# A change to a kernel

A Trainium2 kernel in raw Bass. Each change is traced through the code before it is run; then its result is given, and at the end why.

## The inputs

From the reference program:

~~~python
D_MODEL = 1024
BATCH = 1
SEQ = 256
DEPTH = 2
DEC_BATCH = 8
DEC_SEQ = 4
PAST_LEN = 1024
PAGE_SIZE = 128
N_EVEN = (DEPTH + 1) // 2
N_ODD = DEPTH // 2
D_FF = 2816
EPS = 1e-6
H_A = 8
DH_A = 64
H_IDX = 16
D_IDX = 64
TOPK_MAX = 256
IDX_Q_BLOCK = 64
H_B = 8
DH_B = 64
R_DECAY = 64
R_AAA = 64
R_GATE = 128
D_B_IN = 3 * H_B * DH_B + R_DECAY + R_AAA + R_GATE
LNX_EPS = 64e-5
H_C = 4
DK_C = 64
DV_C = 128
ROPE_BASE = 10000.0
H_D = 4
DK_D = 64
DV_D = 128
CONV_W = 4
CHUNK = 64
D_AB_IN = 3 * H_A * DH_A + H_IDX * D_IDX + D_IDX + H_IDX + D_B_IN
D_AB_OUT = H_A * DH_A + H_B * DH_B
D_CD_IN = 2 * H_C * DK_C + 2 * H_C * DV_C + 2 * H_D * DK_D + 2 * H_D * DV_D + 2 * H_D
D_CD_OUT = H_C * DV_C + H_D * DV_D
kernel_name = 'hybrid_dsa_rwkv7_retnet_mlstm_step'
F32 = jnp.float32
~~~

The reference program's inputs, by name, type and shape:

~~~text
x_prompt: float32 [1, 256, 1024]
x_sample: float32 [8, 4, 1024]
cache_k: float32 [1, 80, 128, 8, 64]
cache_v: float32 [1, 80, 128, 8, 64]
cache_kidx: float32 [1, 80, 128, 64]
state_rwkv: float32 [1, 8, 8, 64, 64]
state_shift: float32 [1, 8, 1792]
state_ret: float32 [1, 8, 4, 64, 128]
state_mlstm_C: float32 [1, 8, 4, 128, 64]
state_mlstm_n: float32 [1, 8, 4, 64]
state_mlstm_m: float32 [1, 8, 4]
state_conv: float32 [1, 8, 3, 512]
page_table: int32 [8, 8]
norm_g: float32 [2, 6, 1024]
ffn_wg: float32 [2, 2, 1024, 2816]
ffn_wu: float32 [2, 2, 1024, 2816]
ffn_wd: float32 [2, 2, 2816, 1024]
ab_w_in: float32 [1, 1024, 4432]
ab_w_out: float32 [1, 1024, 1024]
kidx_g: float32 [1, 64]
rwkv_mu: float32 [1, 1792]
rwkv_w0: float32 [1, 512]
rwkv_w2: float32 [1, 64, 512]
rwkv_a0: float32 [1, 512]
rwkv_a2: float32 [1, 64, 512]
rwkv_g2: float32 [1, 128, 512]
rwkv_kk: float32 [1, 512]
rwkv_ka: float32 [1, 512]
rwkv_rk: float32 [1, 8, 64]
rwkv_lnx_g: float32 [1, 512]
rwkv_lnx_b: float32 [1, 512]
cd_w_in: float32 [1, 1024, 3080]
cd_w_out: float32 [1, 1024, 1024]
ret_gn: float32 [1, 4, 128]
conv_w: float32 [1, 4, 512]
conv_b: float32 [1, 512]
mlstm_if_b: float32 [1, 2, 4]
mlstm_gn: float32 [1, 4, 128]
~~~

## The kernel

This version passes the check below. Parts that the changes do not touch are left out, as marked.

~~~python
from collections import namedtuple
from contextlib import ExitStack
import numpy as np
import concourse.bass as bass
from concourse import mybir
F32 = mybir.dt.float32
I32 = mybir.dt.int32
ALU = mybir.AluOpType
ACT = mybir.ActivationFunctionType
AX_X = mybir.AxisListType.X
P = 128
D_MODEL, D_FF = 1024, 2816
KT = D_MODEL // P
FT = D_FF // P
TP = 256
NB, TS = 8, 4
NS = NB * TS
NT = TP + NS
# ... lines 19 to 25 left out
class Chip:
    def __init__(self, nc, ctx, ins, outs):
# ... lines 28 to 38 left out
        size = RING * 2 * KT * P * 4
# ... lines 40 to 46 left out
        self.ident = sb("ident", [P, P])
        self.ones = sb("ones", [P, P])
        self.half_ones = sb("half_ones", [P, P])
# ... lines 50 to 71 left out
        psum = ctx.enter_context(nc.psum_tensor("psum", [P, 8, BANK], F32))
        self.banks = [psum[:, i] for i in range(8)]
        self.two_banks = [psum[:, 2 * b:2 * b + 2] for b in range(3)]
    def place(self, name, shape, dt, ctx):
        offset, size = self.top, 4 * int(np.prod(shape[1:]))
# ... lines 77 to 189 left out
class Pre:
# ... lines 191 to 196 left out
    def act_high(self, act, n):
        c = self.c
        act.activation(c.xhi[:, n], c.x[:, n], ACT.Copy, scale=c.gains[:, self.gain, n:n + 1]).then_inc(c.xhi_made, 1)
# ... lines 200 to 226 left out
    def pe(self, pe, bank):
        c = self.c
        pe.wait_ge(c.sq_added, 3 * (self.nth + 1))
        pe.matmul(bank[:, 0:NT], c.ones[:, :], self.sqsum[:, :], start=True, stop=True).then_inc(c.pre_sum, 1)
QT = NT // 4
TILES = ((0, 1), (1, 2), (2, 4), (4, 6), (6, 8))
class Tail:
# ... lines 234 to 277 left out
    def dve(self, dve):
        c = self.c
        dve.wait_ge(c.post_sd, self.done + 1)
        dve.reciprocal(self.rpost[:, :], self.sd[:, :]).then_inc(c.post_inverse, 1)
# ... lines 282 to 372 left out
def ffn_stage(c, f, pre, next_gain, prefetch):
# ... lines 374 to 444 left out
    def scalar(act):
# ... lines 446 to 451 left out
        for n in range(KT):
# ... lines 453 to 456 left out
            act.activation(yg[:, n], c.banks[4 + n % 2][:, 0:NT], ACT.Copy, scale=c.gains[:, gain, n:n + 1]).then_inc(y_done, 1)
        tail.act(act, c.banks[6])
    def vector(dve):
        def scale(u, i=0):
# ... lines 461 to 530 left out
def project_pe(c, pe, z_done, npairs, first, pre):
    def one(u, i=0):
# ... lines 533 to 537 left out
        for half in range(2):
# ... lines 539 to 574 left out
def project_values(c, pe, pair, tile_done, tiles=(0, 1, 2), ks=range(KT)):
    pe.wait_ge(c.pair_split, pair + 2)
    for i in tiles:
        t0, n = TOK[i]
        for k in ks:
            cols = slice(t0, t0 + n)
# ... lines 581 to 585 left out
TOK = ((0, P), (P, P), (TP, NS))
def token_rstd_pe(c, pe, rt_sum):
    for i, (t0, n) in enumerate(TOK):
        mm = pe.matmul(c.banks[7][0:n, i:i + 1], c.rstd[0:1, t0:t0 + n], c.ones[0:1, 0:1], start=True, stop=True)
    mm.then_inc(rt_sum, 1)
CH = 5
L = 64
# ... lines 593 to 600 left out
def recurrence(c, z, ymix, ymix_lo, idx, A, par, zlast, shared, pages, small, out):
    nc = c.nc
    S = {}
# ... lines 604 to 608 left out
        S[n] = c.stage_sem(n + "_rk")
# ... lines 610 to 645 left out
    B = c.banks
# ... lines 647 to 649 left out
    def half(q):
        return slice(q * 64, q * 64 + 64)
# ... lines 652 to 668 left out
    def restricted_keys(pool):
        pool.wait_ge(S["x_out"], N_POWERS)
        for h in range(HP):
            pool.tensor_tensor(BKb[:, h], BKt[:, 4, h].rearrange("p (a n) -> p a n", a=1).to_broadcast([P, NB, P]),
                               bmask.rearrange("p (b a) -> p b a", a=1).to_broadcast([P, NB, P]), ALU.mult).then_inc(S["ub_done"], 1)
# ... lines 674 to 678 left out
    def mixing(pool):
# ... lines 680 to 683 left out
        def step(out_, in0, in1, op):
# ... lines 685 to 732 left out
    def inputs(dve, ln):
# ... lines 734 to 751 left out
        def scaled(slot_of, a):
            for q in range(2):
                for c0, c1, n in ((0, 4, L), (4, 5, NS)):
                    cols = slice(c0 * L, c0 * L + (c1 - c0) * n)
# ... lines 756 to 764 left out
        dve.reciprocal(rows8, rows8).then_inc(S["inverse_done"], 1)
# ... lines 766 to 775 left out
    def chunks(dve, ln):
# ... lines 777 to 857 left out
        for h in range(HP):
            dve.wait_ge(S["mean_sum"], h + 1)
            dve.scalar_tensor_tensor(e2[:, h], B[h][:, 0:NT], -1.0 / 64, yT[:, h], ALU.mult, ALU.add).then_inc(S["yc_done"], 1)
        sample_state(0)
        dve.wait_ge(S["yc_done"], HP)
# ... lines 863 to 867 left out
        dve.reciprocal(rows8, rows8).then_inc(S["inverse_done"], 1)
# ... lines 869 to 893 left out
    def decays(act):
# ... lines 895 to 897 left out
        act.activation(e3, e3, ACT.Exp).then_inc(S["w_done"], 1)
        act.activation(e1, e2, ACT.Exp).then_inc(S["w_done"], 1)
        act.wait_ge(S["w_done"], 2)
        act.activation(e2, e2, ACT.Exp, scale=-1.0).then_inc(S["w_done"], 1)
        act.wait_ge(S["kk_max"], 2)
        act.activation(rows8, rows8, ACT.Sqrt).then_inc(S["root_done"], 1)
    def chunks_out(act):
        for h in range(HP):
            act.wait_ge(S["lora_sum"], 2 * HP + h + 1)
            act.activation(Gt[:, h], free[h][:, 0:NT], ACT.Copy).then_inc(S["lora_out"], 1)
# ... lines 908 to 915 left out
        for c_ in range(CH):
            act.wait_ge(S["act_grp"], CH + c_ + 1)
            act.activation(BKt[:, c_], B[1 + (CH + c_) % 3][:, :].rearrange("p (h l) -> p h l", h=HP), ACT.Copy).then_inc(S["act_out"], 1)
        for c_ in range(CH):
            act.wait_ge(S["dve_grp"], 16 + c_)
            act.activation(AKV[:, c_], B[4 + (15 + c_) % 2][:, 0:256].rearrange("p (h n) -> p h n", h=HP), ACT.Copy).then_inc(S["act_out"], 1)
        n = 0
        for it in range(1, 6):
            src, dst = (it - 1) % 2, it % 2
            for g, (m0, m1) in enumerate(GROUPS[it > 1]):
# ... lines 926 to 928 left out
                act.activation(PW[dst][:, m0:m1], B[g][:, 0:w].rearrange("p (m n) -> p m n", n=L), ACT.Copy).then_inc(S["pw_out"], 1)
                if it < 5:
                    act.wait_ge(S["pwt_sum"], n)
                    act.activation(PWT[dst][:, m0:m1], B[3 + g][:, 0:w].rearrange("p (m n) -> p m n", n=L), ACT.Copy).then_inc(S["pwt_out"], 1)
        for h in range(HP):
            act.activation(e3[:, h], Gt[:, h], ACT.Copy, scale=lng[:, h:h + 1]).then_inc(S["lora_out"], 1)
        act.wait_ge(S["i0_sum"], 1)
        act.activation(I0[:, :, :, :], B[5][:, 0:256].rearrange("p (h a t) -> p h a t", h=HP, a=2), ACT.Copy).then_inc(S["i0_out"], 1)
# ... lines 937 to 941 left out
        def outputs(c_, n, bank):
            act.wait_ge(S["y_sum"], n)
            w = L if c_ < 4 else NS
            act.activation(yT[:, :, c_ * L:c_ * L + w], B[bank][:, 0:HP * w].rearrange("p (h t) -> p h t", h=HP), ACT.Copy).then_inc(S["y_out"], 1)
# ... lines 946 to 959 left out
        for h in range(HP):
            act.wait_ge(S["yc_done"], h + 1)
            act.activation(f2[:, h], e2[:, h], ACT.Square).then_inc(S["yc_sq"], 1)
        act.wait_ge(S["i0_sum"], 2)
        act.activation(rows8, B[6][0:8, 0:NT], ACT.Sqrt, scale=1.0 / 64, bias=c.eps[0:8, 3:4]).then_inc(S["root_done"], 1)
# ... lines 965 to 991 left out
    def value_products(pe):
# ... lines 993 to 999 left out
        for c_ in range(CH):
# ... lines 1001 to 1003 left out
            for q in range(2):
                lo = (1 - q) * 64
                for h in range(HP):
                    mm = pe.matmul(B[1 + c_ % 3][lo:lo + n, h * L:h * L + L], v[:, h, c_ * L:c_ * L + n],
                                   c.ident[:, half(q)], start=True, stop=True)
            mm.then_inc(S["act_grp"], 1)
    def chunk_products(pe):
        pe.wait_ge(S["bk_done"], 1)
        for c_ in range(CH):
            pe.wait_ge(S["act_out"], CH + c_ - 2)
            for h in range(HP):
                mm = pe.transpose(B[1 + (CH + c_) % 3][:, h * P:h * P + P], BK[:, h, c_].rearrange("p a l -> p (a l)"), c.ident[:, :])
# ... lines 1016 to 1050 left out
        for it in range(1, 6):
# ... lines 1052 to 1057 left out
            for g, (m0, m1) in enumerate(groups):
# ... lines 1059 to 1074 left out
            for g, (m0, m1) in enumerate(groups):
# ... lines 1076 to 1089 left out
        for h in range(HP):
            pe.matmul(B[h][:, 0:NT], c.half_ones[:, :], e2[:, h], start=True, stop=True).then_inc(S["kk_sum"], 1)
# ... lines 1092 to 1100 left out
        both = [(h, q) for h in range(HP) for q in range(2)]
# ... lines 1102 to 1118 left out
        def inner(c_, bank, n=L):
# ... lines 1120 to 1135 left out
        for h, q in both:
            mm = pe.matmul(B[4][q * 64:q * 64 + NS, h * L:h * L + L], I0[half(q), h, 0], c.ident[half(q), half(q)], start=True, stop=True)
# ... lines 1138 to 1155 left out
        for h, q in both:
            mm = pe.matmul(B[7][half(q), h * NS:h * NS + NS], c.ident[half(q), half(q)], I0[half(q), h, 1], start=False, stop=True, skip_group_check=True)
# ... lines 1158 to 1166 left out
        for h in range(HP):
            pe.matmul(B[h][:, 0:NT], c.half_ones[:, :], yT[:, h], start=True, stop=True).then_inc(S["mean_sum"], 1)
# ... lines 1169 to 1180 left out
        pe.wait_ge(S["yc_done"], HP)
# ... lines 1182 to 1228 left out
def dsa_stage(c, z, vtok, ymix, ymix_lo, idx, pre, joined):
# ... lines 1230 to 1235 left out
    S = {n: c.stage_sem(n + "_ds") for n in (
        "ki_sq", "ki_sum", "ki_sd", "ki_done", "wi_done", "qi_done", "qz_zero", "qz_done",
        "ip_sum", "ip_rel", "ip_acc", "is_sum", "is_rel", "is_used", "is_out",
        "tp_max", "tp_rep", "mp_done", "q_moved", "ts_max", "ts_rep", "ms_done",
        "sp_sum", "ri_done", "nb_done", "sp_exp", "pn_done", "pt_sum", "pt_out", "op_sum", "op_out",
        "ks_sum", "ks_out", "mb_sum", "mb_done", "ss_nb", "ss_exp", "ss_norm", "st_sum", "st_out", "pv_sum", "pv_out", "kv_used")}
    kv_landed = [c.stage_sem(f"kv_landed{i}") for i in range(6)]
    S["par_loaded"] = idx.par_loaded
    with ExitStack() as ctx:
# ... lines 1245 to 1296 left out
        B = c.banks
        q, k, qz_src, ki = z[:, 0:4], z[:, 4:8], z[:, 8:16], z[:, 30]
        def half(u):
            return slice(u * 64, u * 64 + 64)
        def quarter(s):
            return slice(s * NS, s * NS + NS)
# ... lines 1303 to 1368 left out
        def tensor(pe):
# ... lines 1370 to 1385 left out
            pe.matmul(B[0][:, 0:NT], c.half_ones[:, :], kisq[:, :], start=True, stop=True).then_inc(S["ki_sum"], 1)
            pe.wait_ge(S["par_loaded"], 112)
            for t in range(2):
                pe.matmul(B[1][:, t * 16:t * 16 + 16], z[0:16, 31, t * P:t * P + P], c.ident[0:16, 0:16], start=True, stop=True)
# ... lines 1390 to 1431 left out
            def probs_out(h):
# ... lines 1433 to 1435 left out
                for kt in range(2):
                    for t in range(2):
                        mm = pe.transpose(B[2 + h % 2][:, kt * TP + t * P:kt * TP + t * P + P], pa[:, h % 2, t, kt * P:kt * P + P], c.ident[:, :])
# ... lines 1439 to 1449 left out
            def key_scores(g):
# ... lines 1451 to 1458 left out
                for ch, (c0, w) in enumerate(CHUNKS):
# ... lines 1460 to 1467 left out
            for h in range(8):
# ... lines 1469 to 1475 left out
                for t in range(2):
                    mm = pe.matmul(out[t], c.ident[:, :], mp[:, t], start=False, stop=True, skip_group_check=True)
# ... lines 1478 to 1497 left out
            def weights_transposed(g):
                pe.wait_ge(S["ss_norm"], g + 1)
                for m in range(3):
# ... lines 1501 to 1503 left out
                    for j in range(4 * m, min(4 * m + 4, 9)):
                        w = P if j < 8 else NS
                        mm = pe.transpose(B[m][0:w, (j - 4 * m) * P:(j - 4 * m + 1) * P], sc[:, g, j * P:j * P + w], c.ident[:, :])
                    mm.then_inc(S["st_sum"], 1)
            def heads_transposed(g):
                pe.wait_ge(S["pv_out"], g + 1)
                for h in range(HP):
                    mm = pe.transpose(B[6 * g][:, h * P:h * P + P], pa_flat[:, g, h * P:h * P + P], c.ident[:, :])
                mm.then_inc(S["pv_sum"], 1)
            def sample_values(seqs, js):
                g = seqs[0] // 4
                for j in js:
                    for b in seqs:
                        cols = slice(32 * (b % 4), 32 * (b % 4) + 32)
                        if j < NPG:
                            mm = pe.matmul(B[5 + g][cols, :], pts[:, g, j, cols], page_of(VALUE_SLOTS[b], j), start=(j == 0), stop=False)
                        else:
                            mm = pe.matmul(B[5 + g][cols, :], pts[0:NS, g, 8, cols], vtok[0:NS, 2, :], start=False, stop=True)
# ... lines 1522 to 1546 left out
        def pt_out(act, h):
# ... lines 1548 to 1550 left out
            act.activation(pt[:, h % 2], B[2 + h % 2][:, :].rearrange("p (k n) -> p k n", k=2), ACT.Copy).then_inc(S["pt_out"], 1)
        def scalar(act):
# ... lines 1553 to 1561 left out
            def value_rows(i):
                n = TOK[i][1]
# ... lines 1564 to 1567 left out
                act.activation(vtok[0:n, i], B[4 + i][0:n, :], ACT.Copy, scale=rt[0:n, i:i + 1]).then_inc(v_done, 1)
# ... lines 1569 to 1571 left out
            for i, (t0, n) in enumerate(TOK):
                act.activation(rt[0:n, i:i + 1], B[7][0:n, i:i + 1], ACT.Copy).then_inc(rt_ready, 1)
            act.wait_ge(rt_ready, 3)
            act.wait_ge(S["ki_sum"], 1)
            act.activation(kisd[:, :], B[0][:, 0:NT], ACT.Sqrt, scale=1.0 / 64, bias=c.eps[:, 0:1]).then_inc(S["ki_sd"], 1)
# ... lines 1577 to 1592 left out
            def keys_out(g):
                for ch, (c0, w) in enumerate(CHUNKS):
                    act.wait_ge(S["ks_sum"], 4 * g + 4)
                    act.activation(sc[:, g, c0:c0 + w], B[5 + ch][:, 0:w], ACT.Copy).then_inc(S["ks_out"], 1)
            def norm(h):
                act.wait_ge(S["ri_done"], h + 1)
                for t in range(2):
                    ins = act.activation(pa[:, h % 2, t], pa[:, h % 2, t], ACT.Copy, scale=ri[:, h % 2, t:t + 1])
                ins.then_inc(S["pn_done"], 1)
            for h in range(8):
# ... lines 1603 to 1605 left out
                for t in range(2):
                    ins = act.activation(pa[:, h % 2, t], B[h % 2][:, t * TP:(t + 1) * TP], ACT.Exp, scale=SCALE_A, bias=nb_[:, h % 2, t:t + 1],
# ... lines 1608 to 1617 left out
            for g in range(2):
                act.wait_ge(S["ss_nb"], g + 1)
                act.activation(sc[:, g], sc[:, g], ACT.Exp, scale=SCALE_A, bias=nbs[:, g:g + 1], accum_out=rss[:, g:g + 1]).then_inc(S["ss_exp"], 1)
            def weights_out(g):
                for m in range(3):
                    act.wait_ge(S["st_sum"], 3 * g + m + 1)
                    if m < 2:
                        act.activation(pts[:, g, 4 * m:4 * m + 4], B[m][:, :].rearrange("p (j r) -> p j r", j=4), ACT.Copy).then_inc(S["st_out"], 1)
                    else:
                        act.activation(pts[0:NS, g, 8], B[m][0:NS, 0:P], ACT.Copy).then_inc(S["st_out"], 1)
            def values_out(g):
                act.wait_ge(S["kv_used"], NB + 2 * g + 3)
                act.activation(pa_flat[:, g], B[5 + g][:, :], ACT.Copy).then_inc(S["pv_out"], 1)
# ... lines 1631 to 1637 left out
        def vector(dve):
            def ln(ins):
                c.link(dve, "dve", ins)
# ... lines 1641 to 1643 left out
            ln(dve.reciprocal(kisd[:, :], kisd[:, :]))
# ... lines 1645 to 1647 left out
            dve.tensor_tensor(wsel[:, :, :], wmask[:, :, :], B[1][:, 32:64].rearrange("p (a n) -> p a n", a=1).to_broadcast([P, 4, NS]),
# ... lines 1649 to 1693 left out
            def norm(h):
                bf = h % 2
                dve.wait_ge(S["sp_exp"], h + 1)
                dve.reciprocal(ri[:, bf], rs[:, bf]).then_inc(S["ri_done"], 1)
# ... lines 1698 to 1740 left out
            def select():
                dve.tensor_scalar(n_equal[:, :], n_above[:, :], -1.0, float(KS), ALU.mult, ALU.add)
                ln(dve.tensor_tensor_scan(rank[:, :], c.ones[0:NS, 0:1].to_broadcast([NS, KEYS]), iss[:, :], 0.0, ALU.mult, ALU.add))
# ... lines 1744 to 1766 left out
            def masked(g):
                for ch, (c0, w) in enumerate(CHUNKS):
# ... lines 1769 to 1776 left out
            def divided(g):
                dve.wait_ge(S["ss_exp"], g + 1)
                ln(dve.reciprocal(ris[:, g:g + 1], rss[:, g:g + 1]))
# ... lines 1780 to 1797 left out
ST_COLS = 384
EXT = 3 + TP
class CdParams:
    def __init__(self, c, ctx):
# ... lines 1802 to 1816 left out
        self.sel = sb("sel", [P, 4, P])
# ... lines 1818 to 1826 left out
def cd_stage(c, z, vtok, ymix, ymix_lo, params, pre, out):
# ... lines 1828 to 1834 left out
    S = {n: c.sem(n + "_cm") for n in (
        "n_loaded", "rs_loaded", "c_loaded", "rot_sum", "rope_done", "qdec_done", "ext_pad", "conv_out", "conv_done", "silu_done",
        "gate_x", "gate_ln", "gate_arg", "gate_exp", "s_sum", "s_out", "kt_sum", "kt_out", "y_sum", "y_out", "rp_sum", "rp_out",
        "vb_done", "rn_sum", "rn_out", "gut_sum", "m_sum", "e_arg", "e_exp", "qk_sum", "a_done", "emj_sum", "emj_out", "sq_sum", "qsc_done",
        "wt_sum", "c_kept", "kd_sum", "kd_out", "num_sum", "h_done", "cp_sum", "cp_out", "kb_done", "cn_sum", "cn_out", "n_sum", "n_out",
        "mean_sum", "yc_done", "yc_sq", "var_sum", "var_sd", "var_rows", "var_all", "var_used", "gates_done", "padded")}
    with ExitStack() as ctx:
# ... lines 1842 to 1846 left out
        head_cols, head_rows, sel, selq, rows, m0, bm, convT = p_.head_cols, p_.head_rows, p_.sel, p_.selq, p_.rows, p_.m0, p_.bm, p_.convT
        gn, tap, g4 = par[:, 0:8], par[:, 8:28].rearrange("p (a i) -> p a i", i=5), par[:, 28:30]
        spare = c.ring[:, :].rearrange("p s a k m -> p (s a k m)")
        c0 = c.in_pair_hi("c0_cm", [P, NB, 4, 64], 0)[:, :, :, :]
        rs0 = spare[:, 4096:6144].rearrange("p (b h e) -> p b h e", b=NB, h=2)
        c0t = spare[:, 6144:8192].rearrange("p (b h e) -> p b h e", b=NB, h=2)
        ext = ymix[:, :].rearrange("p k t -> p (k t)")[:, 8 * NT - 4 * 315:8 * NT].rearrange("p (a n) -> p a n", a=4)
        spare2 = c.down[:, :].rearrange("p s k m -> p (s k m)")
        scT = spare2[:, 0:8 * ST_COLS].rearrange("p (h n) -> p h n", h=8)
        E = spare2[:, 8 * ST_COLS:12 * ST_COLS].rearrange("p (h n) -> p h n", h=4)
# ... lines 1857 to 1863 stand in the diff
        clast = sb("clast", [P, 4, 3 * (1 + NB)])
        g_rows = sb("g", [P, 9, NT])
        g, gem_rows = g_rows[0:4], g_rows[:, 7]
        gx, gn_, ge, gb, gu, gM, gsc, gem, gws = (g[:, j] for j in range(9))
        negM_rows = sb("negM", [P, NT])
        negM = negM_rows[0:4]
        sd_rows = (negM_rows[:, :], gem_rows)
        car, mnew = sb("car", [4, NB]), sb("mnew", [4, 1 + NB])
        scs = sb("scs", [NS, 8, NS])
        Es = sb("Es", [NS, 4, NS])
# ... lines 1874 to 1880 stand in the diff
        KB_rows = VB_rows[:, :].rearrange("p a b e -> p (a b e)").rearrange("p (h b d) -> p h b d", h=4, b=NB)
        VB, KB = VB_rows[0:NS], KB_rows[0:NS]
        hN = c.xscratch
        yc, ysq = c.xscratch2, z[:, 0:8]
        rsp = spare2[:, 4608:4864].rearrange("p (h e) -> p h e", h=2)
        csp = spare2[:, 4864:5120].rearrange("p (h d) -> p h d", h=4)
        nsp = spare2[0:1, 5120:5376]
        B = c.banks
        vc, vd = vtok[:, 0:3], vtok[:, 3:6]
        Q, K, GC, OG = z[:, 0:2], z[:, 2:4], z[:, 4:8], z[:, 12:16]
        def half(u):
            return slice(u * 64, u * 64 + 64)
# ... lines 1893 to 1896 left out
        def sync(sp):
# ... lines 1898 to 1912 left out
            sp.dma_start(c0t, c.ins["c0t"]).then_inc(S["c_loaded"], 16)
# ... lines 1914 to 1925 left out
            sp.wait_ge(S["num_sum"], 4)
# ... lines 1927 to 1936 left out
        def gpsimd(pool):
            pool.wait_ge(z_done, 1)
            for i, pad in enumerate((negM_rows[:, :], gem_rows, kw[:, 2], vd[NS:64, 2], vd[64:P, 2])):
# ... lines 1940 to 1946 left out
        def vector(dve):
            def ln(ins):
                c.link(dve, "dve", ins)
            def take(u):
                dve.wait_ge(c.pair_done, first + u + 1)
                dve.tensor_tensor(z[:, 2 * u:2 * u + 2], c.two_banks[bank_pair(u, 0 if u < RING else 1)][:, :, 0:NT],
                                  c.rstd[:, :].rearrange("p (a t) -> p a t", a=1).to_broadcast([P, 2, NT]), ALU.mult).then_inc(z_done, 1)
# ... lines 1954 to 1982 left out
            for i in range(4):
                dve.wait_ge(S["rot_sum"], i + 1)
                dve.tensor_tensor(tmp[:, 0], z[:, i], cs[:, 0], ALU.mult)
                ln(dve.tensor_tensor(tmp[:, 1], B[i][:, 0:NT], cs[:, 1], ALU.mult))
                dve.tensor_tensor(z[:, i], tmp[:, 0], tmp[:, 1], ALU.add).then_inc(S["rope_done"], 1)
# ... lines 1988 to 1999 left out
            dve.tensor_tensor(seqs(gsc), m0[:, 1:].rearrange("p (b a) -> p b a", a=1).to_broadcast([4, NB, TS]), seqs(gM), ALU.subtract)
            ln(dve.tensor_tensor(gem, gb, gM, ALU.add))
            dve.tensor_scalar(gws[:, 0:TP], gu[:, 0:TP], gM[:, TP - 1:TP], None, ALU.subtract)
            dve.tensor_tensor(seqs(gws), seqs(gu), gM[:, SEQ::TS].rearrange("p (b a) -> p b a", a=1).to_broadcast([4, NB, TS]), ALU.subtract)
            dve.tensor_tensor(car[:, :], m0[:, 1:], gM[:, SEQ::TS], ALU.subtract)
            dve.tensor_copy(mnew[:, 0:1], gem[:, TP - 1:TP])
            dve.tensor_copy(mnew[:, 1:], gem[:, SEQ::TS]).then_inc(S["gate_arg"], 1)
# ... lines 2007 to 2017 left out
            for h in range(4):
                dve.wait_ge(S["s_sum"], h + 1)
                dve.tensor_tensor(scT[:, h, 0:TP], B[h][:, 0:TP], dmask[:, h], ALU.mult)
                dve.tensor_tensor(scT[:, h, TP:ST_COLS], B[h][:, TP:ST_COLS], dmask[:, h, 0:P], ALU.mult)
                dve.tensor_tensor(scs[:, h], B[h][0:NS, ST_COLS:ST_COLS + NS], dms[:, h], ALU.mult).then_inc(S["s_out"], 1)
            for i in range(4):
                for a in range(4):
                    for dst, src in ((cacc[:, a, 0:TP], ext[:, a, 3 - i:3 - i + TP]), (seqs(cacc[:, a]), es[:, a, :, 3 - i:7 - i])):
# ... lines 2026 to 2032 left out
            def ret_values(hp):
                if hp:
                    dve.wait_ge(S["rn_sum"], 1)
                for p_ in range(2):
                    h = 2 * hp + p_
                    last = dve.tensor_tensor(VB[:, p_], vc[0:NS, 2, h * P:h * P + P].rearrange("p (a e) -> p a e", a=1).to_broadcast([NS, NB, P]),
                                             bm[:, :].rearrange("p (b a) -> p b a", a=1).to_broadcast([NS, NB, P]), ALU.mult)
# ... lines 2040 to 2045 left out
            for i, (t0, n) in enumerate(TOK):
                last = dve.tensor_tensor(kw[0:n, i].rearrange("p (h d) -> p h d", h=4),
                                         B[4 + i // 2][0:n, (i % 2) * 256:(i % 2) * 256 + 256].rearrange("p (h d) -> p h d", h=4),
                                         wS[0:n, i].rearrange("p (h a) -> p h a", a=1).to_broadcast([n, 4, 64]), ALU.mult)
# ... lines 2050 to 2053 left out
            for h in range(4):
# ... lines 2055 to 2057 left out
                dve.scalar_tensor_tensor(E[:, h, TP:ST_COLS], bk[:, P:TP], guT[:, 1, h:h + 1], lmask[:, 0:P], ALU.add, ALU.min)
# ... lines 2059 to 2064 left out
            def weigh_scores(h):
# ... lines 2066 to 2068 left out
                dve.scalar_tensor_tensor(scT[:, 4 + h], bk[:, 0:ST_COLS], 0.125, E[:, h], ALU.mult, ALU.mult)
                dve.scalar_tensor_tensor(scs[:, 4 + h], bk[0:NS, ST_COLS:ST_COLS + NS], 0.125, Es[:, h], ALU.mult, ALU.mult).then_inc(S["a_done"], 1)
# ... lines 2071 to 2074 left out
            for h in range(4):
                dve.wait_ge(S["mean_sum"], h + 1)
                dve.scalar_tensor_tensor(yc[:, h], B[h][:, 0:NT], -1.0 / P, hN[:, h], ALU.mult, ALU.add).then_inc(S["yc_done"], 1)
# ... lines 2078 to 2080 left out
            dve.wait_ge(S["sq_sum"], 1)
            ln(dve.tensor_tensor(qsc[:, :, :], qk[:, 0:2, TP:NT], B[6][:, 0:2 * NS].rearrange("p (h n) -> p h n", h=2), ALU.mult))
            dve.wait_ge(S["n_loaded"], 32)
            for hp in range(2):
                last = dve.tensor_tensor(seqs_(qn[:, hp]), seqs_(qsc[:, hp]), n0t[:, :, hp:hp + 1].to_broadcast([P, NB, TS]), ALU.mult)
            last.then_inc(S["qsc_done"], 1)
            dve.wait_ge(S["wt_sum"], 1)
            dve.tensor_copy(carp[:, :, :], B[7][:, 16:16 + 4 * NB].rearrange("p (h b) -> p h b", h=4))
# ... lines 2089 to 2094 stand in the diff
            def normalised(h, bank):
                dve.wait_ge(S["var_all"], h + 1)
                dve.scalar_tensor_tensor(yc[:, h], yc[:, h], gn[:, h:h + 1], B[bank][:, 0:NT], ALU.mult, ALU.mult).then_inc(S["var_used"], 1)
                dve.wait_ge(S["var_used"], h + 1)
                if h % 4 == 0:
                    dve.wait_ge(S["gates_done"], h + 4)
                dve.tensor_tensor(ymix[:, h], yc[:, h], ymix[:, h], ALU.mult).then_inc(ymix_made, 1)
            def low_part(h):
# ... lines 2103 to 2106 left out
            for i, (t0, n) in enumerate(TOK):
                last = dve.tensor_tensor(kws[0:n, i].rearrange("p (h d) -> p h d", h=4),
                                         B[4 + i // 2][0:n, (i % 2) * 256:(i % 2) * 256 + 256].rearrange("p (h d) -> p h d", h=4),
                                         wt[0:n, i].rearrange("p (h a) -> p h a", a=1).to_broadcast([n, 4, 64]), ALU.mult)
            last.then_inc(S["kd_out"], 1)
            dve.wait_ge(S["n_loaded"], 32)
            ln(dve.tensor_tensor(n0[:, :].rearrange("p (h d) -> p h d", h=4), n0[:, :].rearrange("p (h d) -> p h d", h=4),
                                 carb[:, :].rearrange("p (h a) -> p h a", a=1).to_broadcast([NB, 4, 64]), ALU.mult))
            for h in range(4):
                normalised(h, 6 + h % 2)
                if h:
# ... lines 2118 to 2129 stand in the diff
            for h, bank in zip(range(4, 8), (0, 1, 4, 5)):
                dve.wait_ge(S["mean_sum"], h + 1)
                dve.scalar_tensor_tensor(yc[:, h], B[bank][:, 0:NT], -1.0 / P, hN[:, h], ALU.mult, ALU.add).then_inc(S["yc_done"], 1)
            low_part(3)
            dve.wait_ge(c.pair_masked, first + OUT + 2)
            s1 = (first + OUT + 1) % RING
            low_bits(dve, c.ring_lo[:, s1], c.ring[:, s1], c.whi[:, s1]).then_inc(c.pair_split, 1)
# ... lines 2137 to 2149 left out
        def scalar(act):
            def value_rows(w, i):
                n = TOK[i][1]
# ... lines 2153 to 2156 left out
                act.activation(vtok[0:n, 3 * w + i], B[4 + i][0:n, :], ACT.Copy, scale=rt[0:n, i:i + 1]).then_inc(v_done, 1)
# ... lines 2158 to 2161 left out
            for i, (t0, n) in enumerate(TOK):
                act.activation(rt[0:n, i:i + 1], B[7][0:n, i:i + 1], ACT.Copy).then_inc(rt_ready, 1)
            act.wait_ge(rt_ready, 3)
            act.wait_ge(S["gate_x"], 1)
            c.link(act, "act", act.activation(ge, ge, ACT.Exp))
            act.activation(ge, ge, ACT.Ln, bias=c.ones[0:4, 0:1]).then_inc(S["gate_ln"], 1)
# ... lines 2168 to 2170 left out
            act.activation(gsc[:, TP:NT], gsc[:, TP:NT], ACT.Exp)
            act.activation(gws, gws, ACT.Exp)
            act.activation(car[:, :], car[:, :], ACT.Exp).then_inc(S["gate_exp"], 1)
            for i in range(3):
                value_rows(1, i)
            for h in range(4):
                act.wait_ge(S["y_sum"], h + 1)
                act.activation(hN[:, h], B[h][:, 0:NT], ACT.Copy).then_inc(S["y_out"], 1)
            act.wait_ge(S["conv_done"], 1)
            for a in range(4):
                act.activation(qk[:, a], cacc[:, a], ACT.Silu).then_inc(S["silu_done"], 1)
            for h in range(4):
                act.activation(ymix[:, h], GC[:, h], ACT.Silu).then_inc(S["gates_done"], 1)
            for h in range(4):
                act.wait_ge(S["e_arg"], h + 1)
                act.activation(E[:, h], E[:, h], ACT.Exp)
                act.activation(Es[:, h], Es[:, h], ACT.Exp).then_inc(S["e_exp"], 1)
            act.wait_ge(S["rp_sum"], 1)
            act.activation(rsp[:, :, :], B[4][:, 0:256].rearrange("p (h e) -> p h e", h=2), ACT.Copy).then_inc(S["rp_out"], 1)
            for h in range(4):
                act.wait_ge(S["yc_done"], h + 1)
                act.activation(ysq[:, h], yc[:, h], ACT.Square).then_inc(S["yc_sq"], 1)
# ... lines 2193 to 2204 stand in the diff
                act.activation(KB[:, :, b], kws[0:NS, 2].rearrange("p (h d) -> p h d", h=4), ACT.Copy, scale=bm[:, b:b + 1]).then_inc(S["kb_done"], 1)
            def high_part(h):
                act.wait_ge(ymix_made, h + 1)
# ... lines 2208 to 2213 stand in the diff
                for b in range(NB):
                    act.activation(c0[:, b, h], c0[:, b, h], ACT.Copy, scale=carp[:, h, b:b + 1]).then_inc(S["c_kept"], 1)
            s1 = (first + OUT + 1) % RING
            act.wait_ge(c.ring_landed[s1], 16 * ((first + OUT + 1) // RING + 1))
            act.wait_ge(c.pair_masked, first + OUT + 1)
            act_mask(act, c.whi[:, s1], c.ring[:, s1]).then_inc(c.pair_masked, 1)
            act.wait_ge(S["cp_sum"], 1)
            act.activation(csp[:, :, :], B[2][:, 0:256].rearrange("p (h d) -> p h d", h=4), ACT.Copy).then_inc(S["cp_out"], 1)
            for h in range(4, 8):
                act.wait_ge(S["yc_done"], h + 1)
# ... lines 2224 to 2227 left out
            act.activation(nsp[:, :], B[3][0:1, 256:512], ACT.Copy).then_inc(S["n_out"], 1)
            for h in range(4, 8):
                high_part(h)
        def tensor(pe):
            sg_ = dict(skip_group_check=True)
            BLOCKS = ((0, TP, 0, P), (TP, P, P, P), (ST_COLS, NS, TP, NS))
# ... lines 2234 to 2261 left out
            for hp in range(2):
                pe.wait_ge(S["s_out"], 2 * hp + 2)
                two = (2 * hp, 2 * hp + 1)
                v_ = {h: vc[:, :, h * P:h * P + P] for h in two}
                for h in two:
                    pe.matmul(B[h][:, 0:TP], v_[h][:, 0], scT[:, h, 0:TP], start=True, stop=False, **sg_)
                    pe.matmul(B[h][:, P:TP], v_[h][:, 1], scT[:, h, TP:ST_COLS], start=False, stop=True, **sg_)
                for h in two:
                    pe.matmul(B[h][:, TP:NT], v_[h][0:NS, 2], scs[:, h], start=False, stop=False, **sg_)
                for b in range(NB):
                    o = TP + b * TS
                    for h in two:
                        mm = pe.matmul(B[h][:, o:o + TS], rs0[half(h % 2), b, hp], qdec[half(h % 2), hp, b * TS:b * TS + TS], start=False, stop=True, **sg_)
                mm.then_inc(S["y_sum"], 2)
            pe.wait_ge(S["gate_arg"], 1)
            for i, (t0, n) in enumerate(TOK):
                mm = pe.matmul(B[7][0:n, 4 * i:4 * i + 4], gu[:, t0:t0 + n], c.ident[0:4, 0:4], start=True, stop=True)
            mm.then_inc(S["gut_sum"], 1)
            pe.wait_ge(v_done, 5)
            for i, (t0, n) in enumerate(TOK):
                for hp in range(2):
                    o = (i % 2) * 256 + hp * P
                    mm = pe.transpose(B[4 + i // 2][0:n, o:o + P], K[:, hp, t0:t0 + n], c.ident[:, :])
            mm.then_inc(S["kt_sum"], 1)
            pe.wait_ge(v_done, 6)
            for h in range(4):
                if h >= 1:
                    pe.wait_ge(S["e_arg"], max(h - 1, 1))
                pe.matmul(B[6 + h % 2][:, 0:NT], sel[:, h], negM_rows[:, :], start=True, stop=True).then_inc(S["m_sum"], 1)
            pe.wait_ge(S["kt_out"], 1)
            for h in range(4):
                hf, hp = half(h % 2), h // 2
                for i in range(2):
                    mm = pe.matmul(B[4][hf, hp * P:hp * P + P], kw[:, i, h * 64:h * 64 + 64], vc[:, i, h * P:h * P + P], start=(i == 0), stop=(i == 1))
# ... lines 2296 to 2307 left out
            def query_keys(hp):
                if hp:
                    pe.wait_ge(S["a_done"], 2)
# ... lines 2311 to 2319 left out
            for h in range(4):
                pe.wait_ge(S["y_out"], h + 1)
                pe.matmul(B[h][:, 0:NT], c.ones[:, :], hN[:, h], start=True, stop=True).then_inc(S["mean_sum"], 1)
# ... lines 2323 to 2329 left out
            for i, (t0, n) in enumerate(TOK):
                mm = pe.matmul(B[7][0:n, 4 * i:4 * i + 4], gws[:, t0:t0 + n], c.ident[0:4, 0:4], start=True, stop=True)
            for h in range(4):
                mm = pe.matmul(B[7][:, 16 + h * NB:16 + h * NB + NB], sel[0:4, h], car[:, :], start=True, stop=True)
            mm = pe.matmul(B[7][0:NB, 64:68], car[:, :], c.ident[0:4, 0:4], start=True, stop=True)
            mm.then_inc(S["wt_sum"], 1)
            def squares(hs, out):
                for h in hs:
                    pe.wait_ge(S["yc_sq"], h + 1)
                    mm = pe.matmul(out, head_cols[:, h], ysq[:, h], start=(h == hs[0]), stop=(h == hs[-1]), **sg_)
                mm.then_inc(S["var_sum"], 1)
            def spread(h, bank):
# ... lines 2342 to 2352 stand in the diff
                    mm = pe.transpose(B[4 + i // 2][0:n, o:o + P], qk[:, 2 + hp, t0:t0 + n], c.ident[:, :])
            mm.then_inc(S["kd_sum"], 1)
            spread(0, 6)
# ... lines 2356 to 2386 stand in the diff
            def sample_state(h, bank):
                pe.matmul(B[bank][:, :], vd[:, 2, h * P:h * P + P], KB_rows[:, h].rearrange("p b d -> p (b d)"), start=True, stop=True).then_inc(S["cn_sum"], 1)
            pe.wait_ge(S["padded"], 5)
            pe.wait_ge(S["h_done"], 2)
            mean(4, 0)
            mean(5, 1)
            for h in range(4):
                for i in range(2):
                    mm = pe.matmul(B[2][:, h * 64:h * 64 + 64], vd[:, i, h * P:h * P + P], kws[:, i, h * 64:h * 64 + 64], start=(i == 0), stop=(i == 1))
# ... lines 2396 to 2398 left out
            for i in range(2):
                mm = pe.matmul(B[3][0:1, 256:512], c.ones[:, 0:1], kws[:, i], start=(i == 0), stop=(i == 1))
# ... lines 2401 to 2440 left out
        mm = three_products(pe, c.banks[self.banks[n]][:, 0:NT], c.whi[:, s, n % 2, k], c.ring_lo[:, s, n % 2, k], c.xhi[:, k], self.ymix_lo[:, k],
                            k == 0, k == KT - 1)
        if k == KT - 1:
            mm.then_inc(*((c.pair_done, 1) if n % 2 else (self.out_sum, 1)))
def out_stage(c, name, ymix, ymix_lo, gain, next_gain, prefetch, sent=0, joined=None):
# ... lines 2446 to 2478 left out
    def scalar(act):
# ... lines 2480 to 2483 left out
        for n in range(KT):
# ... lines 2485 to 2491 left out
            act.activation(yg[:, n], c.banks[out_banks[n]][:, 0:NT], ACT.Copy, scale=c.gains[:, gain, n:n + 1]).then_inc(y_done, 1)
# ... lines 2493 to 2569 left out
def lay_out_rwkv(m, i):
# ... lines 2571 to 2573 left out
    cols = np.concatenate([q, k, qi, zb, ki, ki, wi, np.zeros((D_MODEL, 112), np.float32)], 1)
    wv = v.reshape(KT, P, 2048 // 4).transpose(1, 0, 2).reshape(P, 2, 2048).transpose(1, 0, 2)
    m["w_ab"] = np.concatenate([pairs(columns(cols)), wv])
# ... lines 2577 to 2583 left out
    seg = np.ones(NT, np.float32)
# ... lines 2585 to 2588 left out
    same = (s_ < NS) & (t < NS) & (s_ // TS == t // TS)
    g = [np.concatenate([(s_ < t) & x, (s_ <= t) & x], 1) for x in (np.ones((L, L), bool), same)]
# ... lines 2591 to 2606 left out
    row = np.arange(P)
    b2, par, hp, tt = row // 64, row // 32 % 2, row // 4 % 8, row % 4
# ... lines 2609 to 2612 left out
def lay_out_cd(m, i):
    w = i["cd_w_in"][0]
    qc, kc, vc, gc, qkd, vd, ig, fg, og = np.split(w, np.cumsum([256, 256, 512, 512, 512, 512, 4, 4]), axis=1)
# ... lines 2616 to 2618 left out
    m["w_cd"] = np.concatenate([pairs(columns(np.concatenate([qc, kc, gc, qkd, og], 1))), values(vc), values(vd)])
# ... lines 2620 to 2642 left out
    last = np.concatenate([TP - 1 - np.arange(TP), np.tile(TS - 1 - np.arange(TS), P // TS)]).reshape(3, P).T
# ... lines 2644 to 2648 left out
    m["sel"] = np.tile(np.eye(P, 4, dtype=np.float32)[:, :, None], (1, 1, P))
    m["selq"] = (hrow[:, None, None] == (2 * np.arange(2)[:, None] + par[None])[None]).astype(np.float32)
    seg = np.ones(NT, np.float32)
# ... lines 2652 to 2662 left out
    m["c0t"] = np.ascontiguousarray(C.reshape(NB, 2, 2, P, 64).transpose(2, 4, 0, 1, 3).reshape(P, NB, 2, P))
def lay_out(i):
# ... lines 2665 to 2668 left out
    m["ident"] = np.eye(P, dtype=np.float32)
    m["ones"] = np.ones((P, P), np.float32)
    m["half_ones"] = np.kron(np.eye(2, dtype=np.float32), np.ones((64, 64), np.float32))
# ... lines 2672 to 2719 left out
~~~

## The check

Each version is built for the chip and then run in the instruction-level simulator with its race detector on. The run must end, and the outputs must be finite and agree with the reference within bounds. A version can fail by a data race, a semaphore race, a deadlock, NaN or inf, wrong values, a read of memory that it has not written, or a refusal by the build. The simulator fills memory that was never written with NaN and refuses most reads of bytes that still belong to an earlier tile.

## Change 1, to the kernel above

~~~diff
--- before.py
+++ after.py
@@ -1857,7 +1857,8 @@
         n0 = spare2[0:NB, 5376:5632]
         n0t = sb("n0t", [P, NB, 2])
         tmp = sb("tmp", [P, 2, NT])
-        hd, hr = tmp[:, 0], tmp[:, 1]
+        floor_t, size_t, share_t = (tmp[:, 0, 12 * j:12 * j + 12] for j in range(3))
+        both_sizes = ((P, slice(0, 8)), (NS, slice(8, 12)))
         qdec, qsc, qn = sb("qdec", [P, 2, NS]), sb("qsc", [P, 2, NS]), sb("qn", [P, 2, NS])
         cacc = sb("cacc", [P, 4, NT])
         qk = sb("qk", [P, 4, NT])
@@ -1874,7 +1875,6 @@
         kw, kws = sb("kw", [P, 3, 256]), sb("kws", [P, 3, 256])
         wt = sb("wt", [P, 3, 4])
         guT = sb("guT", [P, 3, 4])
-        emj = cacc
         carp = sb("carp", [P, 4, NB])
         carb = sb("carb", [NB, 4])
         VB_rows = c.in_pair_hi("VB_cm", [P, 2, NB, P], 3)
@@ -2089,6 +2089,20 @@
             dve.tensor_copy(carb[:, :], B[7][0:NB, 64:68]).then_inc(wt_made, 1)
             ln(dve.tensor_scalar(wt[:, 0:2], B[7][:, 0:8].rearrange("p (i h) -> p i h", i=2), 0.125, None, ALU.mult))
             ln(dve.tensor_scalar(wt[0:NS, 2], B[7][0:NS, 8:12], 0.125, None, ALU.mult))
+            dve.wait_ge(S["emj_sum"], 2)
+            dve.wait_ge(S["emj_out"], 1)
+            for step in range(3):
+                for n, cols in both_sizes:
+                    den, size = B[1][0:n, cols], size_t[0:n, cols]
+                    if step == 0:
+                        last = dve.scalar_tensor_tensor(size, den, -1.0, floor_t[0:n, cols], ALU.mult, ALU.max)
+                    elif step == 1:
+                        last = dve.tensor_tensor(size, den, size, ALU.max)
+                    else:
+                        last = dve.reciprocal(share_t[0:n, cols], size)
+                if step < 2:
+                    ln(last)
+            last.then_inc(S["emj_out"], 1)
             def reciprocal_rows(i):
                 dve.wait_ge(S["var_sd"], i + 1)
                 dve.reciprocal(sd_rows[i][0:8], sd_rows[i][0:8]).then_inc(S["var_rows"], 1)
@@ -2118,12 +2132,8 @@
                     low_part(h - 1)
             for h in range(4):
                 dve.wait_ge(S["num_sum"], h + 1)
-                dve.wait_ge(S["emj_out"], 4)
-                num, den = B[2 * h][:, 0:NT], B[2 * h + 1][:, 0:NT]
-                ln(dve.scalar_tensor_tensor(hd[:, :], den, -1.0, emj[:, h], ALU.mult, ALU.max))
-                ln(dve.tensor_tensor(hd[:, :], den, hd[:, :], ALU.max))
-                ln(dve.reciprocal(hr[:, :], hd[:, :]))
-                dve.tensor_tensor(hN[:, 4 + h], num, hr[:, :], ALU.mult).then_inc(S["h_done"], 1)
+                dve.wait_ge(S["emj_out"], 3 + h)
+                dve.tensor_tensor(hN[:, 4 + h], B[2 * h][:, 0:NT], cacc[:, h], ALU.mult).then_inc(S["h_done"], 1)
             def sample_state(h, bank):
                 dve.wait_ge(S["cn_sum"], h + 1)
                 dve.tensor_tensor(c0[:, :, h], c0[:, :, h], B[bank][:, :].rearrange("p (b d) -> p b d", b=NB), ALU.add).then_inc(S["cn_out"], 1)
@@ -2193,12 +2203,18 @@
             def deviation(i, bank):
                 act.wait_ge(S["var_sum"], i + 1)
                 act.activation(sd_rows[i][0:8], B[bank][0:8, 0:NT], ACT.Sqrt, scale=1.0 / P, bias=c.eps[0:8, 2:3]).then_inc(S["var_sd"], 1)
+            act.wait_ge(S["emj_sum"], 1)
+            for n, cols in both_sizes:
+                last = act.activation(floor_t[0:n, cols], B[0][0:n, cols], ACT.Exp, scale=-1.0)
+            last.then_inc(S["emj_out"], 1)
             deviation(0, 6)
-            for h in range(4):
-                act.wait_ge(S["emj_sum"], h + 1)
-                act.activation(emj[:, h], B[h][:, 0:NT], ACT.Exp, scale=-1.0).then_inc(S["emj_out"], 1)
+            def shares(*heads):
+                for h in heads:
+                    act.wait_ge(S["emj_sum"], 3 + h)
+                    act.activation(cacc[:, h], B[2 * h + 1][:, 0:NT], ACT.Copy).then_inc(S["emj_out"], 1)
             for h in range(4):
                 act.activation(ymix[:, 4 + h], OG[:, h], ACT.Sigmoid).then_inc(S["gates_done"], 1)
+            shares(0, 1)
             act.wait_ge(S["kd_out"], 1)
             act.wait_ge(S["rn_sum"], 2)
             for b in range(NB):
@@ -2208,6 +2224,7 @@
                 act_mask(act, c.xhi[:, h], ymix[:, h]).then_inc(ymix_high, 1)
             for h in range(4):
                 high_part(h)
+            shares(2, 3)
             act.wait_ge(wt_made, 1)
             act.wait_ge(S["c_loaded"], 32)
             for h in range(4):
@@ -2342,11 +2359,22 @@
                 pe.wait_ge(S["var_rows"], h // 4 + 1)
                 pe.matmul(B[bank][:, 0:NT], head_rows[:, h], sd_rows[h // 4], start=True, stop=True).then_inc(S["var_all"], 1)
             pe.wait_ge(S["qsc_done"], 1)
+            pe.wait_ge(S["yc_done"], 4)
+            for i, (t0, n) in enumerate(TOK):
+                mm = pe.matmul(B[0][0:n, 4 * i:4 * i + 4], gem[:, t0:t0 + n], c.ident[0:4, 0:4], start=True, stop=True)
+            mm.then_inc(S["emj_sum"], 1)
             squares(range(4), B[6][0:8, 0:NT])
+            pe.wait_ge(S["a_done"], 4)
             for h in range(4):
-                pe.wait_ge(S["yc_done"], h + 1)
-                pe.matmul(B[h][:, 0:NT], sel[:, h], gem_rows, start=True, stop=True).then_inc(S["emj_sum"], 1)
-            pe.wait_ge(S["a_done"], 4)
+                one = c.ones[:, 0:1]
+                pe.matmul(B[1][:, h:h + 1], scT[:, 4 + h, 0:P], one, start=True, stop=True)
+                pe.matmul(B[1][:, 4 + h:5 + h], scT[:, 4 + h, P:TP], one, start=True, stop=False)
+                pe.matmul(B[1][:, 4 + h:5 + h], scT[:, 4 + h, TP:ST_COLS], one, start=False, stop=True)
+            for h in range(4):
+                if h % 2 == 0:
+                    pe.matmul(B[1][0:NS, 8 + h:10 + h], qn[:, h // 2], c.half_ones[:, 0:P:64], start=True, stop=False)
+                mm = pe.matmul(B[1][0:NS, 8 + h:9 + h], scs[:, 4 + h], c.ones[0:NS, 0:1], start=False, stop=h % 2 == 1)
+            mm.then_inc(S["emj_sum"], 1)
             for i, (t0, n) in enumerate(TOK):
                 for hp in range(2):
                     o = (i % 2) * 256 + hp * P
@@ -2356,31 +2384,34 @@
             spread(1, 7)
             pe.wait_ge(S["qsc_done"], 1)
             pe.wait_ge(S["c_loaded"], 32)
-            pe.wait_ge(S["emj_out"], 4)
+            pe.wait_ge(S["emj_out"], 1)
             for hp in range(2):
                 two = (2 * hp, 2 * hp + 1)
                 if hp:
                     pe.wait_ge(S["kd_out"], 1)
                     pe.wait_ge(S["var_used"], 4)
-                sides = []
                 for h in two:
                     v_ = vd[:, :, h * P:h * P + P]
-                    sides += [(h, 2 * h, v_[:, 0], v_[:, 1], v_[0:NS, 2]), (h, 2 * h + 1, c.ones[:, :], c.ones[:, :], c.ones[0:NS, :])]
-                for h, bn, l0, l1, l2 in sides:
-                    pe.matmul(B[bn][:, 0:TP], l0, scT[:, 4 + h, 0:TP], start=True, stop=False, **sg_)
-                    pe.matmul(B[bn][:, P:TP], l1, scT[:, 4 + h, TP:ST_COLS], start=False, stop=True, **sg_)
+                    pe.matmul(B[2 * h][:, 0:TP], v_[:, 0], scT[:, 4 + h, 0:TP], start=True, stop=False, **sg_)
+                    pe.matmul(B[2 * h][:, P:TP], v_[:, 1], scT[:, 4 + h, TP:ST_COLS], start=False, stop=True, **sg_)
                 if hp == 0:
                     for h in (2, 3):
                         pe.wait_ge(S["var_used"], h - 1)
                         spread(h, 6 + h % 2)
-                for h, bn, l0, l1, l2 in sides:
-                    pe.matmul(B[bn][:, TP:NT], l2, scs[:, 4 + h], start=False, stop=False, **sg_)
+                    pe.wait_ge(S["emj_out"], 2)
+                for h in two:
+                    for i, (t0, n) in enumerate(TOK):
+                        mm = pe.matmul(B[2 * h + 1][:, t0:t0 + n], share_t[0:n, 4 * i + h:4 * i + h + 1].to_broadcast([n, P]), c.ident[0:n, 0:n],
+                                  start=True, stop=True, **sg_)
+                    mm.then_inc(S["emj_sum"], 1)
+                for h in two:
+                    pe.matmul(B[2 * h][:, TP:NT], vd[0:NS, 2, h * P:h * P + P], scs[:, 4 + h], start=False, stop=False, **sg_)
                 for b in range(NB):
                     o = TP + b * TS
                     for h in two:
-                        pe.matmul(B[2 * h][:, o:o + TS], c0t[half(h % 2), b, hp], qsc[half(h % 2), hp, b * TS:b * TS + TS], start=False, stop=True, **sg_)
-                for h in two:
-                    pe.matmul(B[2 * h + 1][:, TP:NT], c.ones[half(h % 2), :], qn[half(h % 2), hp], start=False, stop=True, **sg_).then_inc(S["num_sum"], 1)
+                        mm = pe.matmul(B[2 * h][:, o:o + TS], c0t[half(h % 2), b, hp], qsc[half(h % 2), hp, b * TS:b * TS + TS], start=False, stop=True, **sg_)
+                        if b == NB - 1:
+                            mm.then_inc(S["num_sum"], 1)
             def mean(h, bank):
                 pe.wait_ge(S["h_done"], h - 3)
                 pe.matmul(B[bank][:, 0:NT], c.ones[:, :], hN[:, h], start=True, stop=True).then_inc(S["mean_sum"], 1)
~~~

### Trace

1. The diff in order.
 - `hd, hr` go. `floor_t, size_t, share_t` become columns 0:12, 12:24, 24:36 of `tmp[:, 0]`. `both_sizes` is ([P], 0:8) and ([NS], 8:12).
 - The alias `emj = cacc` goes.
 - gains a block after `wt`: it waits `emj_sum`≥2 and `emj_out`≥1, does three passes, the first two reading B[1], and increments `emj_out`.
 - The DVE head loop becomes one multiply of B[2h] by `cacc[:, h]`, waiting `emj_out`≥3+h.
 - ACT gains the floor Exp from B[0] before `deviation(0, 6)`, then `shares(0, 1)` after the sigmoids and `shares(2, 3)` after the high parts.
 - PE gets gem transposes into B[0], denominators into B[1], share broadcasts into B[2h+1], and moved `num_sum` increments.

2. Layout of the small tiles. For TOK i=0,1,2 the gem matmul writes B[0][0:128,0:4], [0:128,4:8] and [0:32,8:12]. Each is gem transposed by `ident[0:4,0:4]`. ACT reads exactly ([128],0:8) and ([32],8:12), so no unwritten PSUM is read. The denominator for head h sits at columns h, 4+h and 8+h, the same order. The broadcast reads `4 * i + h`: for h=3 these are 3, 7, 11. All three layouts agree.

3. Are the denominators the old sums? Scores hold s on partitions and t on columns. Column h sums `scT[:, 4 + h, 0:P]` (s<128, t<128). Column 4+h adds `P:TP` and `TP:ST_COLS` (s<128 and s≥128, both for t 128..255). The old code summed the same blocks. For samples, `half_ones[:, 0:P:64]` is [128,2], with ones on partitions 0..63 in one column and 64..127 in the other. So `qn[:, h // 2]` gives both heads' half sums at columns 8+h and 9+h, and `scs[:, 4 + h]` is added to each. Same values.

4. Written bits in B[1]. Each prompt group at column 4+h runs start then accumulate with no other start between; column h is a single matmul. For h=0 the sample start clears bank bits over quadrant 0, then sets columns 8,9. The h=0 matmul adds to 8 and the h=1 matmul adds to 9 with stop. For h=2 the start clears bits again and sets 10,11; finished data in 8,9 stays, as the Trainium skill (PSUM page) says only bits are cleared. Would the group check object, since `skip_group_check` is absent? The pair opens once and closes once in that bank before the next start. Whether the builder dislikes one-column members of a two-column group is not shown, and the printed lines show no refusal.

5. Can PE overwrite banks still read? The new `yc_done`≥4 precedes gem into B[0], so the DVE reads of B[0..3] are complete. B[1] also follows `a_done`≥4. The old code wrote B[0..3] before that `a_done` wait, so those score readers were not in these banks. B[0] becomes a numerator bank only after `emj_out`≥1, the floor Exp. B[1] takes share 0 only after `emj_out`≥2, by which time the reciprocal has finished and the earlier B[1] reads with it. B[5] and B[7] for heads 2 and 3 follow `kd_out` and `var_used`≥4, which retire the readers of the transposes and spreads.

6. Semaphore counts. `emj_sum` is all PE: 1 gem, 2 denominators, 3 and 4 for heads 0 and 1, 5 and 6 for heads 2 and 3. ACT waits 3+h, correct for 3, 4, 5, 6. `emj_out` goes 1 (ACT floor), 2 (DVE), 3..6 (ACT). Could ACT's third come before DVE's second? ACT waits `emj_sum`≥3, which PE issues only after its own `emj_out`≥2. The DVE wait of 3+h is then met only by that head's copy. No two increments compete.

7. Is there a cycle at `shares(0, 1)`, which now stands before `high_part`? PE reaches `emj_sum` 3 after `spread(2)` and `spread(3)`, needing `var_used` 1 and 2. DVE gives these in `normalised(0)` and `normalised(1)`. Both precede `low_part(0)`, whose body is left out and may wait on `ymix_high`. `normalised(0)` needs `gates_done`≥4, already made by the ACT Silus. Spreads 0 and 1 need `var_rows` 1, after `deviation(0, 6)`, which ACT has passed. So ACT is released. `kd_out` needs only the transposes, issued just after `emj_sum` 2.

8. The later half. `shares(2, 3)` waits `emj_sum` 5. PE needs `var_used` 4, given in `normalised(3)`. DVE may sit in low parts 0 and 1 on the way, and ACT's high parts 0..2 run before `shares(2, 3)`. `high_part(3)` needs `ymix_made` 4, from `normalised(3)`. No PE wait in this stretch depends on `h_done`. DVE h=2 waits `emj_out` 5 and is served.

9. The early DVE block needs `emj_sum` 2, hence `a_done` 4 and `qsc_done`. `qsc_done` is printed earlier in DVE order. The calls of `weigh_scores` are on left-out lines; the definition and those gaps precede the `wt` code, and nothing in the diff moves them. PE's `squares` waits on `yc_sq`, which ACT makes before the floor wait, and the gem increment precedes `squares`. ACT and PE do not block each other.

10. Ordering inside the DVE passes. Step 0 forms max(-den, floor), step 1 max(den, size), step 2 the reciprocal. Each reads one PSUM tensor at most. Only the second op of a pass is linked. DVE is strict FIFO per the Trainium skill (PSUM page), and the rope code likewise lets one link cover the unlinked op before it. `size` in step 1 is updated in place at identical addresses.

11. Who else touches `tmp`? Printed users are DVE rope ops, long before `yc_done`. ACT's floor write follows through PE's `yc_done`≥4. `share_t` must survive until heads 2 and 3; the printed DVE code between writes `kws`, `n0`, `yc`, `ymix` and, in `reciprocal_rows`, `sd_rows`. The body of `low_part` is left out. `cacc` is rewritten by ACT after its own Silu reads, as `emj` was: PE waits `silu_done`≥4 before it issues the matmuls whose `emj_sum` ACT waits for.

12. Broadcast matmul: stationary `share_t` column repeated to [n,128], moving `ident[0:n,0:n]`, giving share[j] on all partitions at t0+j. Columns 0..287 are covered, so ACT reads only written data. The later multiply takes B[2h] from PSUM and `cacc` from SBUF, which is legal.

13. Later reuse. `num_sum` is on each head's last c0t matmul, after all score reads, so the sync wait for 4 still covers scratch reuse. `mean(5, 1)` waits `h_done` 2, which implies `emj_out` 4, so B[1] and B[3] have been copied out. gem rows are rewritten only by `deviation(1)`, after a later PE increment. The removed `padded` concern is moot: only rows 0:4 of gem are read.

14. Weighing: no certain fault appears. The riskiest new access is the share broadcast into B[1] over the denominators, closed by `pe.wait_ge(S["emj_out"], 2)`. The residual doubts are the unskipped two-column group and hidden uses of `tmp`. The forecast is a pass.

Verdict before the run: it passes the check (chance of passing: 82 in 100).

### Result

The version passed the check.

## Why change 1 passed

A near version failed with a data race:

~~~text
PsumBankConflict: PSUM bank conflict (core 0): PE WRITE(psum) and the earlier PE WRITE(psum) both use PSUM bank 1, partitions 0-31, and nothing orders them: the earlier instruction is PE instruction #7966 and engine PE is only synchronized with PE instructions through #7946. PSUM collision: two Tensor Engine matmuls from different row tiles (stationary operands at SBUF partitions 0 and 64, tiling mode 64x32) write the same PSUM bank quadrant (partitions 0-31 and 0-31) without ordering. The PE array runs different row tiles of one tiling mode concurrently; on trn2 this is NRT error 1004 (PSUM_COLLISION) at 4 or more fp32 columns per matmul and silently wrong sums at 1-2 columns.
[cut]
~~~

From that version to this one:

~~~diff
--- before.py
+++ after.py
@@ -2367,10 +2367,12 @@
             pe.wait_ge(S["a_done"], 4)
             for h in range(4):
-                hf, one = half(h % 2), c.ones[:, 0:1]
+                one = c.ones[:, 0:1]
                 pe.matmul(B[1][:, h:h + 1], scT[:, 4 + h, 0:P], one, start=True, stop=True)
                 pe.matmul(B[1][:, 4 + h:5 + h], scT[:, 4 + h, P:TP], one, start=True, stop=False)
                 pe.matmul(B[1][:, 4 + h:5 + h], scT[:, 4 + h, TP:ST_COLS], one, start=False, stop=True)
-                pe.matmul(B[1][0:NS, 8 + h:9 + h], scs[:, 4 + h], c.ones[0:NS, 0:1], start=True, stop=False)
-                mm = pe.matmul(B[1][0:NS, 8 + h:9 + h], qn[hf, h // 2], c.ones[hf, 0:1], start=False, stop=True)
+            for h in range(4):
+                if h % 2 == 0:
+                    pe.matmul(B[1][0:NS, 8 + h:10 + h], qn[:, h // 2], c.half_ones[:, 0:P:64], start=True, stop=False)
+                mm = pe.matmul(B[1][0:NS, 8 + h:9 + h], scs[:, 4 + h], c.ones[0:NS, 0:1], start=False, stop=h % 2 == 1)
             mm.then_inc(S["emj_sum"], 1)
             for i, (t0, n) in enumerate(TOK):
~~~

The easiest place to break is the sample denominators in B[1], partitions 0-31. The rule comes from the message and the Trainium skill's PSUM page: matmuls from different row tiles of one tiling mode must not write one bank and quadrant unordered.

The near version used `qn[hf, h // 2]` against `c.ones[hf, 0:1]`. There `hf` is partitions 0-63 for even heads and 64-127 for odd ones, with 32 output partitions: the message's "SBUF partitions 0 and 64, tiling mode 64x32" and bank 1. The message gives an id for only one of the two matmuls; the pair is likely two neighbouring heads' `qn` products.

This version issues `qn[:, h // 2]` over all 128 partitions with moving operand `c.half_ones[:, 0:P:64]`, which is [128, 2]. The zeros in each column separate the two heads, so one matmul writes both sums at `8 + h:10 + h`. The `scs` products start at partition 0 for every head, as do the score sums, so no write into B[1] there comes from a row tile at partition 64.

The remaining half-partition products, `c0t[half(h % 2), b, hp]`, write B[2h], a different bank for each head of a pair. The share broadcasts start at partition 0. The simulator pass does not establish the chip's behaviour.

The trace in hindsight. The forecast was right, but no step tested row tiles. Step 3 came nearest: it noted the [128,2] `half_ones` operand, for its values only. Step 14 names as riskiest "the share broadcast into B[1] over the denominators"; the near run puts it in the `qn` products.
Step 13 is false in "The removed `padded` concern is moot: only rows 0:4 of gem are read": the diff removes no `padded` wait, and `spread` for h of 4 and above reads all of `gem_rows` through `sd_rows[1]`. Its "gem rows are rewritten only by `deviation(1)`" is false too: `reciprocal_rows(1)` inverts `sd_rows[1][0:8]` in place on DVE, and `spread` for h of 4 and above waits for it through `var_rows` 2.
The other counts hold: `emj_sum` 1 to 6, `emj_out` 1 to 6, columns 0 to 287.
Step 4's doubt about the two-column group and step 11's about hidden uses of `tmp` are settled for the checker by the pass. Steps 7, 8, 9 and 11 leaned on left-out bodies or calls.

To carry over. When per-head matmuls on partition halves are moved so that both halves write one PSUM bank and quadrant, compare the stationary operands' start partitions and tile sizes. Different row tiles of one tiling mode must not write one PSUM bank and quadrant unordered: order them, give them separate banks or quadrants, or use one full-height matmul with a masked operand, as here.
